# A change to a kernel

A Trainium2 kernel in Tile for eight cores. Each change is traced through the code before it is run; then its result is given, and at the end why.

## The inputs

From the reference program:

~~~python
D_MODEL = 1024
BATCH = 1
SEQ = 1024
DEPTH = 2
N_A_LAYERS = DEPTH // 2
N_B_LAYERS = DEPTH - N_A_LAYERS
MLSTM_HEADS = 8
MLSTM_QK_DIM = D_MODEL // 2 // MLSTM_HEADS
MLSTM_V_DIM = D_MODEL // MLSTM_HEADS
MLSTM_CHUNK = 64
MLSTM_SPLITS = [MLSTM_HEADS * MLSTM_QK_DIM, MLSTM_HEADS * MLSTM_QK_DIM, MLSTM_HEADS * MLSTM_V_DIM,
                MLSTM_HEADS * MLSTM_V_DIM, MLSTM_HEADS, MLSTM_HEADS]
MLSTM_IN = sum(MLSTM_SPLITS)
FOX_HEADS = 16
FOX_HEAD_DIM = D_MODEL // FOX_HEADS
FOX_BLOCK = 128
D_FF = 2816
CONV_WIDTH = 3
EPS = 1e-6
kernel_name = 'hybrid_mlstm_fox_yoco_trunk'
_drawn_inputs = setup_float32
def setup_float32(seed: int = 0) -> dict:
    key = jax.random.key(0)
    ks = jax.random.split(key, 24)
    D, H = D_MODEL, MLSTM_HEADS
    f32 = jnp.float32
    def nrm(k, shape, scale):
        return jax.random.normal(k, shape, f32) * scale
    def gain(k, shape):
        return 1.0 + 0.05 * jax.random.normal(k, shape, f32)
    x = jax.random.normal(ks[0], (BATCH, SEQ, D), f32)
    norm_mix_pre = gain(ks[1], (DEPTH, D))
    norm_mix_post = gain(ks[2], (DEPTH, D))
    norm_ffn_pre = gain(ks[3], (DEPTH, D))
    norm_ffn_post = gain(ks[4], (DEPTH, D))
    mlstm_w_in = nrm(ks[5], (N_A_LAYERS, D, MLSTM_IN), D ** -0.5)
    mlstm_b_gate = jnp.concatenate([
        nrm(ks[6], (N_A_LAYERS, H), 0.1),
        jax.random.uniform(ks[7], (N_A_LAYERS, H), f32, minval=3.0, maxval=6.0)], axis=-1)
    mlstm_norm = gain(ks[8], (N_A_LAYERS, H * MLSTM_V_DIM))
    mlstm_w_out = nrm(ks[9], (N_A_LAYERS, H * MLSTM_V_DIM, D), (H * MLSTM_V_DIM) ** -0.5)
    kv_norm = gain(ks[10], (D,))
    kv_w = nrm(ks[11], (D, 2 * D + FOX_HEADS), D ** -0.5)
    kv_b_f = jax.random.uniform(ks[12], (FOX_HEADS,), f32, minval=1.0, maxval=6.0)
    fox_w_qg = nrm(ks[13], (N_B_LAYERS, D, 2 * D), D ** -0.5)
    fox_w_out = nrm(ks[14], (N_B_LAYERS, D, D), D ** -0.5)
    ffn_w_up = nrm(ks[15], (DEPTH, D, 2 * D_FF), D ** -0.5)
    ffn_conv_w = nrm(ks[16], (DEPTH, CONV_WIDTH, 2 * D_FF), CONV_WIDTH ** -0.5)
    ffn_conv_b = nrm(ks[17], (DEPTH, 2 * D_FF), 0.02)
    ffn_w_down = nrm(ks[18], (DEPTH, D_FF, D), D_FF ** -0.5)
    return {'x': x, 'norm_mix_pre': norm_mix_pre, 'norm_mix_post': norm_mix_post,
            'norm_ffn_pre': norm_ffn_pre, 'norm_ffn_post': norm_ffn_post,
            'mlstm_w_in': mlstm_w_in, 'mlstm_b_gate': mlstm_b_gate, 'mlstm_norm': mlstm_norm,
            'mlstm_w_out': mlstm_w_out, 'kv_norm': kv_norm, 'kv_w': kv_w, 'kv_b_f': kv_b_f,
            'fox_w_qg': fox_w_qg, 'fox_w_out': fox_w_out, 'ffn_w_up': ffn_w_up,
            'ffn_conv_w': ffn_conv_w, 'ffn_conv_b': ffn_conv_b, 'ffn_w_down': ffn_w_down}
def setup_float32(seed=0):
    import zlib
    import numpy as np
    out = dict(_drawn_inputs(seed))
    spreads = {}
    factors = {}
    for name, (base, spread) in spreads.items():
        noise = np.random.default_rng([zlib.crc32(name.encode()), seed]).standard_normal(out[name].shape)
        drawn = base * np.exp(spread * noise) if base else spread * noise
        out[name] = __import__('jax').numpy.asarray(drawn.astype(out[name].dtype))
    for name, factor in factors.items():
        out[name] = (out[name] * factor).astype(out[name].dtype)
    return out
def setup_inputs():
    return {k: jnp.asarray(v).astype(jnp.bfloat16) for k, v in setup_float32(0).items()}
~~~

## The kernel

This version passes the check below. Parts that the changes do not touch are left out, as marked.

~~~python
from contextlib import ExitStack
from concourse import bass, mybir
F32 = mybir.dt.float32
BF = mybir.dt.bfloat16
ACT = mybir.ActivationFunctionType
ALU = mybir.AluOpType
AX = mybir.AxisListType
G8 = [list(range(8))]
EPS = 1e-6
D = 1024
NEG = -1.0e30
SEGS = ((0, 512), (512, 384), (896, 128))
NCH = 11
def input_shard_spec():
    c8 = ("core_a", "core_b", "hbm")
    return {"x": (None, c8, None), "mlstm_norm": (None, c8)}
def kernel(tc, ins, outs):
    nc = tc.nc
    pid = nc.partition_id()
    V, A, P, T, Y = nc.vector, nc.scalar, nc.gpsimd, nc.tensor, nc.sync
    sync_dep = mybir.DependencyInfo(mybir.DependencyClass.Sync, mybir.DependencyReason.DATA)
    with ExitStack() as es:
        cst = es.enter_context(tc.sbuf_pool(name="cst", bufs=1))
# ... lines 24 to 27 left out
        tmp = es.enter_context(tc.sbuf_pool(name="tmp", bufs=2))
        sml = es.enter_context(tc.sbuf_pool(name="sml", bufs=2))
# ... lines 30 to 32 left out
        def mm_tile(name):
            return mmp.tile([128, 1024], F32, name=name, tag="mm")
        def tp_tile(shape, dt, name):
            return tpp.tile(shape, dt, name=name, tag="tp")
        def rtile(shape, dt, name, off):
            return reg.tile(shape, dt, name=name, tag=name, offset=off)
        def r2tile(shape, dt, name, off):
            return rg2.tile(shape, dt, name=name, tag=name, offset=off)
        def after(inst, *deps):
            for d in deps:
                if d is not None:
                    tc.add_manual_dep(inst.ins, d.ins.name, sync_dep, reason="dma_gate")
            return inst
        A.preload_act_table_set("natural_log_exp_and_others")
        x_sb = cst.tile([128, D], BF, name="x_sb")
        Y.dma_start(out=x_sb[:], in_=ins["x"][0])
        nrow = cst.tile([40, 128], BF, name="nrow")
        A.dma_start(out=nrow[0:16, :], in_=ins["norm_mix_pre"].rearrange("l (k p) -> (l k) p", p=128))
        win = wts.tile([128, 8, 386], BF, name="win", tag="wqk")
# ... lines 52 to 59 left out
        bgb = cst.tile([128, 16], BF, name="bgb")
        Y.dma_start(out=bgb[:], in_=ins["mlstm_b_gate"][0:1, :].partition_broadcast(128))
        mnw = cst.tile([128, 128], BF, name="mnw")
        Y.dma_start(out=mnw[:], in_=ins["mlstm_norm"][0:1, :].partition_broadcast(128))
        ones = cst.tile([128, 128], F32, name="ones")
        V.memset(ones[:], 1.0)
        idf = cst.tile([128, 128], F32, name="idf")
        P.affine_select(idf[:], ones[:], pattern=[[-1, 128]], compare_op=ALU.is_equal, fill=0.0, base=0, channel_multiplier=1)
        idb = cst.tile([128, 128], BF, name="idb")
        V.tensor_copy(idb[:], idf[:])
        mhalf = cst.tile([128, 8], F32, name="mhalf")
        V.memset(mhalf[:], -0.5)
        def rstd(src, name):
            r = sml.tile([128, src.shape[-1]], F32, name=name)
            P.tensor_tensor(r[:], src, mhalf[:, 0 : src.shape[-1]], ALU.pow)
            return r
        def diag(r, name, r2=None):
            d = tmp.tile([128, 128], BF, name=name, tag=name)
            if r2 is None:
                V.tensor_scalar(d[:], idb[:], r, None, ALU.mult)
            else:
                V.tensor_scalar(d[:], idb[:], r, r2, ALU.mult, ALU.mult)
            return d
        def junk():
            return tmp.tile([128, 1024], BF, name="jk", tag="jk", bufs=1)
        def warm(n):
            w = tp_tile([128, 512], F32, "warm")
            for _ in range(n):
                T.matmul(w[:], idb[:], x_sb[:, 0:512], start=True, stop=True)
        def stats(proj, wb, name, xres=None):
            st = sml.tile([128, 3, 4], F32, name="st")
            V.memset(st[:, :, 3:4], 0.0)
            V.memset(st[:, 0, 3:4], EPS)
            yw = act.tile([128, D], BF, name=name + "yw", tag="yw")
            for q, (c, n) in enumerate(SEGS):
                sl = slice(c, c + n)
                y = proj(q)
                ys = tmp.tile([128, 512], BF, name="ys", tag="ys", bufs=1)
                A.copy(ys[:, 0:n], y)
                j = junk()
                A.activation(j[:, 0:n], y, ACT.Square, scale=1.0 / 32, accum_out=st[:, 0, q : q + 1])
                V.tensor_tensor(yw[:, sl], ys[:, 0:n], wb[:, sl], ALU.mult)
                if xres is None:
                    continue
                j = junk()
                A.activation(j[:, 0:n], yw[:, sl], ACT.Square, scale=1.0 / 32, accum_out=st[:, 1, q : q + 1])
                j = tmp.tile([128, 512], BF, name="jv", tag="jv", bufs=1)
                V.tensor_tensor_reduce(j[:, 0:n], yw[:, sl], xres[:, sl], 2.0 / D, 0.0, ALU.mult, ALU.add, st[:, 2, q : q + 1])
            sm = sml.tile([128, 3], F32, name="sm")
            k = 3 if xres is not None else 1
            V.tensor_reduce(sm[:, 0:k], st[:, 0:k, :], AX.X, ALU.add)
            return yw, sm
        def turned(xb, dB, yw=None, dA=None):
            hps = [tp_tile([128, 4, 128], F32, "hps") for _ in range(2)]
            for kt in range(8):
                sl = slice(kt * 128, kt * 128 + 128)
                o = hps[kt // 4][:, kt % 4, :]
                T.matmul(o, xb[:, sl], dB[:], start=True, stop=yw is None)
                if yw is not None:
                    T.matmul(o, yw[:, sl], dA[:], start=False, stop=True)
            return hps
        def post(proj, xres, xb, s0, wb, name):
            yw, sm = stats(proj, wb, name, xres)
            warm(12)
            r = rstd(sm[:, 0:1], "r1")
            u = sml.tile([128, 1], F32, name="u")
            V.scalar_tensor_tensor(u[:], sm[:, 1:2], r[:], sm[:, 2:3], ALU.mult, ALU.add)
            s1 = sml.tile([128, 1], F32, name="s1")
            V.scalar_tensor_tensor(s1[:], u[:], r[:], s0, ALU.mult, ALU.add)
            t1 = sml.tile([128, 1], F32, name="t1")
            V.tensor_scalar(t1[:], s1[:], 0.0, EPS, ALU.max, ALU.add)
            r2 = rstd(t1[:], "r2")
            dB = diag(r2[:], "dB")
            dA = diag(r[:], "dA", r2[:])
            return r, yw, s1, turned(xb, dB, yw, dA)
        def update(r, yw, xres, name):
            x1 = xres if name != "a" else act.tile([128, D], F32, name=name + "x", tag="xr")
            x1b = act.tile([128, D], BF, name=name + "xb", tag="xb")
            V.scalar_tensor_tensor(x1[:], yw[:], r[:], xres[:], ALU.mult, ALU.add)
            A.copy(x1b[:], x1[:])
            return x1, x1b
        def gather(hps, wcol):
            halls = [rtile([128, 8, 256], BF, f"hall{p}", p * 4096) for p in range(4)]
            srcs = [r2tile([128, 256], BF, f"hs{p}", 512 * p) for p in range(4)]
            if wcol is None:
                for p in range(2):
                    A.copy(srcs[p][:], hps[0][:, 2 * p : 2 * p + 2, :])
                    V.tensor_copy(srcs[2 + p][:], hps[1][:, 2 * p : 2 * p + 2, :])
            else:
                for p in range(2):
                    for q in range(2):
                        kt = 2 * p + q
                        A.activation(
                            srcs[p][:, q * 128 : q * 128 + 128], hps[0][:, kt, :], ACT.Copy, scale=ncol[:, wcol + kt : wcol + kt + 1]
                        )
                    V.tensor_tensor(
                        srcs[2 + p][:].rearrange("p (k t) -> p k t", k=2),
                        hps[1][:, 2 * p : 2 * p + 2, :],
                        ncol[:, wcol + 4 + 2 * p : wcol + 6 + 2 * p].unsqueeze(2).broadcast_to([128, 2, 128]),
                        ALU.mult,
                    )
            with tc.collective(replica_groups=G8, shared_outs=[h[:] for h in halls], sems=4) as cc:
                incs = []
                for p in range(4):
                    incs.append(
                        cc.remote_dma_broadcast_einops(halls[p][:], srcs[p][:], remote_sem=cc.sems[p], repeat="R p f -> S p R f")
                    )
                for p in range(4):
                    cc.wait_inc(cc.sems[p], incs[p], acquire=[halls[p][:]])
            return halls
        def hrhs(halls, kt, hf):
            o = (kt % 2) * 128
            return halls[kt // 2][:, 4 * hf : 4 * hf + 4, o : o + 128]
        def hlhs(halls, kt, r):
            o = (kt % 2) * 128
            return halls[kt // 2][:, r, o : o + 128]
        def a2a(dst, src):
            with tc.collective(replica_groups=G8, shared_outs=[dst], sems=1) as cc:
                n = cc.remote_dma_broadcast_einops(dst, src, remote_sem=cc.sems[0], rearrange="R p S f -> S p R f")
                cc.wait_inc(cc.sems[0], n, acquire=[dst])
        def out_proj(mixA, wo, then=None):
            def seg(q):
                c, n = SEGS[q]
                y = mm_tile("yo")
                for r in range(8):
                    m = T.matmul(y[:, 0:n], mixA[:, r, :], wo[:, r, c : c + n], start=r == 0, stop=r == 7)
                if q == 0 and then:
                    then(m)
                return y[:, 0:n]
            return seg
        def log_sigmoid(z, n, name):
            az = sml.tile([128, n], F32, name=name + "az")
            V.scalar_tensor_tensor(az[:], z, -1.0, z, ALU.mult, ALU.min)
            e = sml.tile([128, n], F32, name=name + "e")
            A.activation(e[:], az[:], ACT.Exp)
            A.activation(e[:], e[:], ACT.Ln, bias=ones[:, 0:1])
            lf = sml.tile([128, n], F32, name=name + "lf")
            V.scalar_tensor_tensor(lf[:], z, 0.0, e[:], ALU.min, ALU.subtract)
            return lf
        def cumsum(lf, nh, name):
            n = nh * 8
            cs = tp_tile([128, 2 * n], F32, name + "cs")
            T.matmul(cs[:, 0:n], utri[:], lf, start=True, stop=True)
            T.matmul(cs[:, n : 2 * n], ones[:], lf, start=True, stop=True)
            inc = sml.tile([128, nh, 9], F32, name=name + "inc")
            V.memset(inc[:, :, 0:1], 0.0)
            for h in range(nh):
                V.tensor_tensor_scan(inc[:, h, 1:9], ones[:, 0:8], cs[:, n + 8 * h : n + 8 * h + 8], 0.0, ALU.mult, ALU.add)
            F = sml.tile([128, nh, 8], F32, name=name + "F")
            V.tensor_tensor(F[:], cs[:, 0:n].rearrange("p (h b) -> p h b", b=8), inc[:, :, 0:8], ALU.add)
            return F
        def split3(src, dst, name):
            cur = src
            for k in range(3):
                V.tensor_copy(dst(k), cur)
                if k < 2:
                    nx = sml.tile(list(src.shape), F32, name=f"{name}r{k}")
                    V.tensor_tensor(nx[:], cur, dst(k), ALU.subtract)
                    cur = nx[:]
        PAIRS = {0: ((0, 1), (2, 3)), 1: ((0, 1), (2, 3), (4, 5), (6, 7))}
        def piece(i, hf):
            t0 = max(128 * i, 512 * hf)
            return t0, 512 * hf + 512 - t0
        j = junk()
        ss = sml.tile([128, 2], F32, name="ss")
        A.activation(j[:, 0:512], x_sb[:, 0:512], ACT.Square, scale=1.0 / 32, accum_out=ss[:, 0:1])
        jv = tmp.tile([128, 512], BF, name="jv", tag="jv", bufs=1)
        V.tensor_tensor_reduce(jv[:], x_sb[:, 512:1024], x_sb[:, 512:1024], 1.0 / D, 0.0, ALU.mult, ALU.add, ss[:, 1:2])
        t0e = sml.tile([128, 1], F32, name="t1")
        V.tensor_scalar(t0e[:], ss[:, 0:1], ss[:, 1:2], EPS, ALU.add, ALU.add)
        r0 = rstd(t0e[:], "r2")
        s0 = cst.tile([128, 1], F32, name="s0")
        V.tensor_add(s0[:], ss[:, 0:1], ss[:, 1:2])
        tpn = tp_tile([128, 40], BF, "tpn")
        T.transpose(tpn[:, 0:16], nrow[0:16, :], idb[:16, :16])
        ncol = cst.tile([128, 40], F32, name="ncol")
# ... lines 236 to 238 left out
        hps = turned(x_sb, dB)
        H = gather(hps, 0)
        warm(8)
        utri = cst.tile([128, 128], F32, name="utri")
        P.affine_select(utri[:], ones[:], pattern=[[1, 128]], compare_op=ALU.is_ge, fill=0.0, base=0, channel_multiplier=-1)
        mkp = cst.tile([128, 128], F32, name="mkp")
        V.tensor_scalar(mkp[:], utri[:], NEG, -NEG, ALU.mult, ALU.add)
        mktb = cst.tile([128, 128], BF, name="mktb")
        V.tensor_scalar(mktb[:], mkp[:], -1.0, None, ALU.mult)
        mkrb = cst.tile([128, 128], BF, name="mkrb")
# ... lines 249 to 251 left out
        sel24 = cst.tile([24, 8, 128], BF, name="sel24")
# ... lines 253 to 267 left out
        after(Y.dma_start(out=win[:, :, 128:256], in_=w_in[:, :, bass.ds(pid * 128 + 2048, 128)]), first_mm)
        wo = [wts.tile([128, 8, D], BF, name="wo0", tag="wo")]
        def load_wo(t, src, *dep):
            sv = src.rearrange("(r p) d -> p r d", p=128)
            for q in range(4):
                after(Y.dma_start(out=t[:, 2 * q : 2 * q + 2, :], in_=sv[:, 2 * q : 2 * q + 2, :]), *dep)
        def load_up(l, c, *dep):
            w = wts.tile([128, 8, 512], BF, name=f"wup{l}_{c}", tag=f"wup{c}")
            src = ins["ffn_w_up"][l].rearrange("(k p) c -> p k c", p=128)
            for gv in range(2):
                c0 = gv * 2816 + c * 256
                after(Y.dma_start(out=w[:, :, gv * 256 : gv * 256 + 256], in_=src[:, :, c0 : c0 + 256]), *dep)
            return w
        def load_down(l, c, *dep):
            w = rtile([128, 2, D], BF, f"wdn{l}_{c}", c * 4096)
            src = ins["ffn_w_down"][l].rearrange("(f p) d -> p f d", p=128)
            after(Y.dma_start(out=w[:], in_=src[:, 2 * c : 2 * c + 2, :]), *dep)
            return w
        wpost = []
        def load_wpost(nm, l, *dep):
            t = cst.tile([128, D], BF, name=f"{nm}{l}", tag="wpost", bufs=2)
            after(Y.dma_start(out=t[:], in_=ins[nm][l : l + 1, :].partition_broadcast(128)), *dep)
            wpost.append(t)
        load_wpost("norm_mix_post", 0)
        load_wo(wo[0], ins["mlstm_w_out"][0])
        wup = [[load_up(0, 0)]]
        cwr = act.tile([44, 2, 4, 128], BF, name="cwr", tag="yw")
        for l in range(2):
            Y.dma_start(out=cwr[:, l, 0:3, :], in_=ins["ffn_conv_w"][l].rearrange("j (t p) -> t j p", p=128))
            Y.dma_start(out=cwr[:, l, 3, :], in_=ins["ffn_conv_b"][l].rearrange("(t p) -> t p", p=128))
        bfx = cst.tile([128, 2], BF, name="bfx")
        Y.dma_start(out=bfx[:], in_=ins["kv_b_f"].rearrange("(o c) -> o c", o=1)[:, bass.ds(pid * 2, 2)].partition_broadcast(128))
        load_wpost("norm_ffn_post", 0)
        wup[0] += [load_up(0, 1)]
        wkq = wts.tile([128, 8, 514], BF, name="wkq", tag="wqk")
        kvw = ins["kv_w"].rearrange("(k p) c -> p k c", p=128)
        qgw = ins["fox_w_qg"][0].rearrange("(k p) c -> p k c", p=128)
        Y.dma_start(out=wkq[:, :, 0:128], in_=kvw[:, :, bass.ds(pid * 128, 128)])
        Y.dma_start(out=wkq[:, :, 128:256], in_=kvw[:, :, bass.ds(pid * 128 + 1024, 128)])
        Y.dma_start(out=wkq[:, :, 256:258], in_=kvw[:, :, bass.ds(pid * 2 + 2048, 2)])
        Y.dma_start(out=wkq[:, :, 258:386], in_=qgw[:, :, bass.ds(pid * 128 + 1024, 128)])
        Y.dma_start(out=wkq[:, :, 386:514], in_=qgw[:, :, bass.ds(pid * 128, 128)])
        wup[0] += [load_up(0, c) for c in range(2, 5)]
        mnh = cst.tile([128, 128], F32, name="mnh")
        sgw = r2tile([128, 8, 128], BF, "sgw", 6208)
        def o_proj(ops, rs):
            for r in rs:
                for kt in range(8):
                    T.matmul(ops[:, r % 4 * 128 : r % 4 * 128 + 128], hlhs(H, kt, r), win[:, kt, 128:256], start=kt == 0, stop=kt == 7)
        vaug = r2tile([128, 8, 130], BF, "vaug", 4096)
        V.memset(vaug[:, :, 128:129], 1.0)
        bgf = cst.tile([128, 2], F32, name="bgf")
        V.tensor_copy(bgf[:, 0:1], bgb[:, bass.ds(pid, 1)])
        V.tensor_copy(bgf[:, 1:2], bgb[:, bass.ds(pid + 8, 1)])
        gz = act.tile([128, 8, 2], F32, name="gz")
        for rg in range(2):
# ... lines 324 to 330 left out
        for rg in range(2):
            pv = vps[rg][:].rearrange("p (r c) -> p r c", c=256)
            A.copy(vaug[:, rg * 4 : rg * 4 + 4, 0:128], pv[:, :, 0:128])
        qT = rtile([64, D], BF, "qT", 24576)
        kT = rtile([64, D], BF, "kT", 26624)
        V.tensor_scalar(qT[:, 0:512], qk[0:64, 0:512], 0.125, None, ALU.mult)
        Ff = cumsum(lf[:], 1, "lm")
        o_proj(opa, (2, 3))
        ac = act.tile([128, 8], F32, name="ac")
        V.tensor_sub(ac[:], gz[:, :, 0], Ff[:, 0, :])
        a3 = sml.tile([128, 24], BF, name="a3")
        split3(ac[:], lambda k: a3[:, 8 * k : 8 * k + 8], "sa")
        atp = tp_tile([24, 128], BF, "atp")
        T.transpose(atp[:], a3[:], idb[:])
        opb = mm_tile("opb")
        o_proj(opb, (4, 5, 6, 7))
        aT = sml.tile([24, 128], BF, name="aT")
        V.tensor_copy(aT[:], atp[:])
        abc = mm_tile("abc")
        for b in range(8):
            T.matmul(abc[:, b * 128 : b * 128 + 128], sel24[:, b, :], aT[:], start=True, stop=True)
        Mb = rtile([128, D], F32, "Mb", 16384)
        for hf in range(2):
            sl = slice(hf * 512, hf * 512 + 512)
            V.tensor_tensor_scan(
                Mb[:, sl], ones[:, 0:1].broadcast_to([128, 512]), abc[:, sl], 0.0 if hf == 0 else Mb[:, 511:512], ALU.mult, ALU.max
            )
        A.copy(kT[:, 0:512], qk[64:128, 0:512])
        A.activation(qT[:, 512:1024], qk[0:64, 512:1024], ACT.Copy, scale=0.125)
        A.copy(kT[:, 512:1024], qk[64:128, 512:1024])
        th = junk()
        A.activation(th[:, 0:512], opa[:], ACT.Tanh, scale=0.5)
        A.activation(th[:, 512:1024], opb[:, 0:512], ACT.Tanh, scale=0.5)
        hsT = r2tile([128, 8, 128], BF, "hsT", 0)
        hsA = r2tile([128, 8, 128], BF, "hsA", 2048)
        where = [{}, {}]
        enm = act.tile([128, 8], F32, name="enm")
        def st_unit(hf, pi):
            ps = mm_tile("stp")
            dx = rtile([128, D], BF, f"dx{pi % 2}", 28672 + 2048 * (pi % 2))
            pt = rtile([128, D], BF, f"pt{hf}{pi}", 32768 + 2048 * (2 * hf + pi))
            o = 0
            for i in PAIRS[hf][pi]:
                t0, w = piece(i, hf)
                T.matmul(ps[:, o : o + w], kT[:, 128 * i : 128 * i + 128], qT[:, t0 : t0 + w], start=True, stop=True)
                A.activation(dx[:, o : o + w], Mb[:, t0 : t0 + w], ACT.Exp, bias=ac[:, i : i + 1], scale=-1.0)
                if 128 * i >= 512 * hf:
                    dd = dx[:, o : o + 128]
                    P.affine_select(dd, dd, pattern=[[1, 128]], compare_op=ALU.is_ge, fill=0.0, base=0, channel_multiplier=-1)
                where[hf][i] = (pt, o, t0)
                o += w
            V.tensor_tensor(pt[:, 0:o], ps[:, 0:o], dx[:, 0:o], ALU.mult)
        def exp_neg_m():
            mcp = tp_tile([128, 8], F32, "mcp")
            for b in range(8):
                T.matmul(mcp[:, b : b + 1], Mb[:, b * 128 : b * 128 + 128], idf[:, 0:1], start=True, stop=True)
            mt = sml.tile([128, 8], F32, name="mt")
            V.tensor_tensor(mt[:], Ff[:, 0, :], mcp[:], ALU.add)
            A.activation(enm[:], mt[:], ACT.Exp, scale=-1.0)
        def num(hf):
            nps = mm_tile("nps")
            for jj in range(4):
                jb = 4 * hf + jj
                for i in range(jb + 1):
                    pt, o, t0 = where[hf][i]
                    c = o + 128 * jb - t0
                    T.matmul(nps[:, jj * 256 : jj * 256 + 129], pt[:, c : c + 128], vaug[:, i, 0:129], start=i == 0, stop=i == jb)
            return nps
        def head_norm(hf, nps):
            nv = nps[:].rearrange("p (j c) -> p j c", c=256)
            ss4 = sml.tile([128, 4], F32, name="ss4")
            den = sml.tile([128, 4], F32, name="den")
            A.activation(den[:], nv[:, :, 128], ACT.Abs)
            for jj in range(4):
                j = junk()
                A.activation(j[:, 0:128], nv[:, jj, 0:128], ACT.Square, accum_out=ss4[:, jj : jj + 1])
            V.tensor_tensor(den[:], den[:], enm[:, 4 * hf : 4 * hf + 4], ALU.max)
            V.scalar_tensor_tensor(den[:], den[:], EPS, den[:], ALU.mult, ALU.mult)
            V.scalar_tensor_tensor(den[:], ss4[:], 1.0 / 128, den[:], ALU.mult, ALU.add)
            return rstd(den[:], "r4")
        def head_out(hf, nps, ff):
            nv = nps[:].rearrange("p (j c) -> p j c", c=256)
            hs = tmp.tile([128, 4, 128], BF, name="hs", tag="ho")
            tpt = tp_tile([128, 512], BF, "hst")
            for jj in range(4):
                V.scalar_tensor_tensor(hs[:, jj, :], nv[:, jj, 0:128], ff[:, jj : jj + 1], sgw[:, 4 * hf + jj, :], ALU.mult, ALU.mult)
            for jj in range(4):
                T.transpose(tpt[:, jj * 128 : jj * 128 + 128], hs[:, jj, :], idb[:])
            for g in range(2):
                A.copy(hsT[:, 4 * hf + 2 * g : 4 * hf + 2 * g + 2, :], tpt[:, g * 256 : g * 256 + 256].rearrange("p (j c) -> p j c", c=128))
        st_unit(0, 0)
        st_unit(0, 1)
        V.tensor_scalar(mnh[:], mnw[:], 0.5, None, ALU.mult)
        V.scalar_tensor_tensor(
            sgw[:], th[:].rearrange("p (r c) -> p r c", c=128), 1.0, mnh[:].unsqueeze(1).broadcast_to([128, 8, 128]), ALU.add, ALU.mult
        )
        st_unit(1, 0)
        exp_neg_m()
        n0 = num(0)
        st_unit(1, 1)
        st_unit(1, 2)
        st_unit(1, 3)
        f0 = head_norm(0, n0)
        n1 = num(1)
        f1 = head_norm(1, n1)
        head_out(0, n0, f0)
        head_out(1, n1, f1)
        A.preload_act_table_set("gelu_apprx_tanh_and_others")
        a2a(hsA[:], hsT[:])
        tpn = tp_tile([128, 40], BF, "tpn")
        T.transpose(tpn[:], nrow[:], idb[:40, :40])
        V.tensor_copy(ncol[:, 16:40], tpn[:, 16:40])
        cw = []
        for l in range(2):
            c = cst.tile([128, 4, 44], F32, name=f"cw{l}")
            cwp = tp_tile([128, 4, 44], BF, "cwp")
            for g in range(4):
                T.transpose(cwp[:, g, :], cwr[:, l, g, :], idb[:44, :44])
            V.tensor_copy(c[:], cwp[:])
            cw.append(c)
        for kt in range(8):
            V.tensor_scalar(wkq[:, kt, 0:258], wkq[:, kt, 0:258], ncol[:, 32 + kt : 33 + kt], None, ALU.mult)
            V.tensor_scalar(wkq[:, kt, 258:514], wkq[:, kt, 258:514], ncol[:, 8 + kt : 9 + kt], None, ALU.mult)
        hal = act.tile([128, 9, 16], BF, name="hal")
        V.memset(hal[:, 0:1, :], 0.0)
        def ffn(hps, l, wcol, name, mid, upd):
            hb = act.tile([128, 8, 2], BF, name=name + "hb", tag="hb")
            for g in range(2):
                V.tensor_tensor(
                    hb[:, 4 * g : 4 * g + 4, :],
                    hps[g][:, :, 126:128],
                    ncol[:, wcol + 4 * g : wcol + 4 * g + 4].unsqueeze(2).broadcast_to([128, 4, 2]),
                    ALU.mult,
                )
            with tc.collective(replica_groups=G8, shared_outs=[hal[:, 1:9, :]], sems=1) as cc:
                n = cc.remote_dma_broadcast_einops(
                    hal[:, 1:9, :], hb[:].rearrange("p k t -> p (k t)"), remote_sem=cc.sems[0], repeat="R p f -> S p R f"
                )
                cc.wait_inc(cc.sems[0], n, acquire=[hal[:, 1:9, :]])
            hT = r2tile([128, 8, 130], BF, name + "hT", 5632)
            V.tensor_tensor(
                hT[:, 4:8, 2:130], hps[1][:], ncol[:, wcol + 4 : wcol + 8].unsqueeze(2).broadcast_to([128, 4, 128]), ALU.mult
            )
            for kt in range(4):
                A.activation(hT[:, kt, 2:130], hps[0][:, kt, :], ACT.Copy, scale=ncol[:, wcol + kt : wcol + kt + 1])
            res = upd()
            halo = V.tensor_copy(hT[:, :, 0:2], hal[:, bass.ds(pid, 1), :].rearrange("p o (k t) -> p (o k) t", t=2))
            mid(halo)
            gall = r2tile([128, 22, 128], BF, name + "g", 0)
            def gate(c, ys):
                gl = tmp.tile([128, 2, 128], F32, name="gl", tag="gl")
                A.activation(gl[:], ys[0][:], ACT.Gelu_apprx_tanh)
                (V if c == NCH - 1 else P).tensor_tensor(gall[:, 2 * c : 2 * c + 2, :], gl[:], ys[1][:], ALU.mult)
            prev = None
            for c in range(NCH):
                u = mm_tile("up")
                w = wup[l][c]
                for gv in range(2):
                    for q in range(2):
# ... lines 490 to 494 left out
                ys = [tmp.tile([128, 2, 128], F32, name=f"cy{gv}", tag=f"cy{gv}") for gv in range(2)]
                for gv in range(2):
                    y = ys[gv]
                    us = tmp.tile([128, 2, 130], F32, name=f"us{gv}", tag=f"us{gv}")
# ... lines 499 to 519 left out
            def seg(q):
                c, n = SEGS[q]
                y2 = mm_tile("ydn")
                for f in range(22):
                    T.matmul(y2[:, 0:n], gall[:, f, :], wdn[l][f // 2][:, f % 2, c : c + n], start=f == 0, stop=f == 21)
                return y2[:, 0:n]
            return seg, res
        wdn = []
        def mid0(halo):
            wup[0] += [load_up(0, c, halo) for c in range(7, NCH)]
            wdn.append([load_down(0, c, halo) for c in range(NCH)])
            wo.append(wts.tile([128, 8, D], BF, name="wo1", tag="wo"))
            load_wpost("norm_mix_post", 1)
            load_wo(wo[1], ins["fox_w_out"][0], halo)
        def mid1(halo):
            load_wpost("norm_ffn_post", 1)
            wdn.append([load_down(1, c, halo) for c in range(NCH)])
        warm(8)
        r, yw, s1, hps = post(out_proj(hsA, wo[0], lambda m: wup[0].extend([load_up(0, c, m) for c in (5, 6)])), x_sb, x_sb, s0[:], wpost[0], "a")
        y1, (x1, x1b) = ffn(hps, 0, 16, "f0", mid0, lambda: update(r, yw, x_sb, "a"))
        r, yw, s2, hps = post(y1, x1, x1b, s1[:], wpost[1], "b")
        H = gather(hps, None)
        warm(9)
        x2, x2b = update(r, yw, x1, "b")
        vps = [mm_tile("vps0"), mm_tile("vps1")]
        kps = mm_tile("kps")
        first_mm = None
        for kt in range(8):
            for r_ in range(8):
                c0 = (r_ % 4) * 256
                m = T.matmul(vps[r_ // 4][:, c0 : c0 + 130], hlhs(H, kt, r_), wkq[:, kt, 128:258], start=kt == 0 and c0 % 512 == 0, stop=kt == 7 and c0 % 512 > 0)
                first_mm = first_mm or m
            for hf in range(2):
                T.matmul(kps[:, hf * 512 : hf * 512 + 512], wkq[:, kt, 0:128], hrhs(H, kt, hf), start=kt == 0, stop=kt == 7)
        wup.append([load_up(1, c, first_mm) for c in range(NCH)])
        va2 = r2tile([128, 8, 2, 66], BF, "va2", 4096)
        V.memset(va2[:, :, :, 64:65], 2.0)
        bfxf = cst.tile([128, 2], F32, name="bfxf")
        V.tensor_copy(bfxf[:], bfx[:])
        c6 = act.tile([128, 8, 2, 32], BF, name="c6")
        V.memset(c6[:], 0.0)
        c6v = c6[:].rearrange("p b h c -> p h b c")
        fz = act.tile([128, 2, 8], F32, name="fz")
# ... lines 563 to 570 left out
        kTh = [rtile([99, D], BF, f"kTh{h}", 16384 + 2048 * h) for h in range(2)]
        qTh = [[rtile([99, 512], BF, f"qTh{h}{hf}", 20480 + 1024 * (2 * h + hf)) for hf in range(2)] for h in range(2)]
        for h in range(2):
            P.memset(kTh[h][64:96, :], 0.0)
            P.memset(kTh[h][64:65, :], 1.0)
            for hf in range(2):
                P.memset(qTh[h][hf][64:96, :], 0.0)
                P.memset(qTh[h][hf][96:99, :], 1.0)
        qps = [tp_tile([128, 512], F32, "qps0")]
        def q_proj(hf, kts):
            for kt in kts:
                T.matmul(qps[hf][:, 0:512], wkq[:, kt, 386:514], hrhs(H, kt, hf), start=kt == 0, stop=kt == 7)
        q_proj(0, range(5))
        lf2 = log_sigmoid(fz[:].rearrange("p h b -> p (h b)"), 16, "lx")
        A.copy(kTh[0][0:64, 0:512], kps[0:64, 0:512])
        Cc = cumsum(lf2[:], 2, "lx")
        q_proj(0, range(5, 8))
        qps.append(mm_tile("qps1"))
        q_proj(1, range(8))
        for rg in range(2):
            pv = vps[rg][:].rearrange("p (r c) -> p r c", c=256)
            for h in range(2):
                A.copy(va2[:, 4 * rg : 4 * rg + 4, h, 0:64], pv[:, :, h * 64 : h * 64 + 64])
        A.activation(qTh[0][0][0:64, :], qps[0][0:64, :], ACT.Copy, scale=0.125)
        sg = r2tile([128, 8, 128], BF, "sgx", 6208)
        gps = mm_tile("gps")
        def g_proj(rs):
            for r_ in rs:
                for kt in range(8):
                    T.matmul(gps[:, r_ * 128 : r_ * 128 + 128], hlhs(H, kt, r_), wkq[:, kt, 258:386], start=kt == 0, stop=kt == 7)
        nC = sml.tile([128, 2, 8], F32, name="nC")
        V.tensor_scalar(nC[:], Cc[:], -1.0, None, ALU.mult)
        split3(nC[:], lambda k: c6v[:, :, :, k], "sc")
        ctp = tp_tile([35, 1024], BF, "ctp")
        for b in range(8):
            T.transpose(ctp[:, b * 128 : b * 128 + 128], c6[:, b, :, :].rearrange("p h c -> p (h c)")[:, 0:35], idb[:])
        V.tensor_copy(kTh[1][0:64, 0:512], kps[64:128, 0:512])
        V.tensor_scalar(qTh[1][0][0:64, :], qps[0][64:128, :], 0.125, None, ALU.mult)
        for hf in range(2):
            sl = slice(hf * 512, hf * 512 + 512)
            A.copy(kTh[0][96:99, sl], ctp[0:3, sl])
            V.tensor_copy(kTh[1][96:99, sl], ctp[32:35, sl])
            if hf == 0:
                A.copy(kTh[0][0:64, 512:1024], kps[0:64, 512:1024])
                A.activation(kTh[1][0:64, 512:1024], kps[64:128, 512:1024], ACT.Copy)
        A.activation(qTh[0][1][0:64, :], qps[1][0:64, 0:512], ACT.Copy, scale=0.125)
        V.tensor_scalar(qTh[1][1][0:64, :], qps[1][64:128, 0:512], 0.125, None, ALU.mult)
        def pass1(h, hf):
            mx = sml.tile([128, 4], F32, name="mx")
            def block(jj):
                jb = 4 * hf + jj
                ps = mm_tile("s1")
                w = 128 * jb + 128
                for c0 in range(0, w, 512):
                    cn = min(512, w - c0)
                    last = c0 + cn == w
                    T.matmul(
                        ps[:, c0 : c0 + cn], qTh[h][hf][:, 128 * jj : 128 * jj + 128], kTh[h][:, c0 : c0 + cn], start=True, stop=not last
                    )
                    if last:
                        T.matmul(ps[:, w - 128 : w], idb[:], mkrb[:], start=False, stop=True)
                V.tensor_reduce(mx[:, jj : jj + 1], ps[:, 0:w], AX.X, ALU.max)
            def rows():
                nmb = sml.tile([128, 4], BF, name="nmb")
                V.tensor_scalar(nmb[:], mx[:], -1.0, None, ALU.mult)
                mr = tp_tile([128, 512], F32, "mr")
                for jj in range(4):
                    T.matmul(mr[64:65, jj * 128 : jj * 128 + 128], nmb[:, jj : jj + 1], idb[:], start=True, stop=True)
                A.copy(qTh[h][hf][64:65, :], mr[64:65, :])
            return [lambda jj=jj: block(jj) for jj in range(4)], rows
        og = [tmp.tile([128, 4, 128], BF, name=f"og{hf}", tag="ho") for hf in range(2)]
# ... lines 642 to 658 left out
        def pv(h, hf):
            op = tp_tile([128, 4, 66], F32, "op")
            for jj in range(4):
                jb = 4 * hf + jj
                for i in range(jb + 1):
                    pt, o, t0 = where2[h, hf, i]
                    c = o + 128 * jb - t0
                    T.matmul(op[:, jj, 0:65], pt[:, c : c + 128], va2[:, i, h, 0:65], start=i == 0, stop=i == jb)
            rs = sml.tile([128, 4], F32, name="rs")
            V.reciprocal(rs[:], op[:, :, 64])
            for jj in range(4):
                V.scalar_tensor_tensor(
                    og[hf][:, jj, h * 64 : h * 64 + 64], op[:, jj, 0:64], rs[:, jj : jj + 1], sg[:, 4 * hf + jj, h * 64 : h * 64 + 64], ALU.mult, ALU.mult
                )
        def turn(hf):
            tpt = tp_tile([128, 512], BF, "ogt")
            for jj in range(4):
                T.transpose(tpt[:, jj * 128 : jj * 128 + 128], og[hf][:, jj, :], idb[:])
            A.copy(ogT[:, 4 * hf : 4 * hf + 4, :], tpt[:].rearrange("p (j c) -> p j c", c=128))
        (a00, r00), (a10, r10), (a01, r01), (a11, r11) = pass1(0, 0), pass1(1, 0), pass1(0, 1), pass1(1, 1)
        b00, b10, b01, b11 = pass2(0, 0), pass2(1, 0), pass2(0, 1), pass2(1, 1)
        def g_out():
            th = junk()
            A.activation(th[:], gps[:], ACT.Tanh, scale=0.5)
            P.tensor_scalar(sg[:].rearrange("p r c -> p (r c)"), th[:], 1.0, None, ALU.add)
        gch = [lambda k=k: g_proj((2 * k, 2 * k + 1)) for k in range(4)]
        order = [a00[0], a00[1], gch[0], a00[2], a00[3], gch[1], a10[0], a10[1], r00, gch[2], a10[2], a10[3], gch[3], g_out]
        order += [a01[0], b00[0], r10, a01[1], b00[1], a01[2], b10[0], a01[3], b10[1]]
        order += [a11[0], r01, lambda: pv(0, 0), a11[1], b01[0], a11[2], b01[1], lambda: pv(1, 0), a11[3], b01[2], b01[3]]
        order += [lambda: turn(0), r11, b11[0], b11[1], lambda: pv(0, 1), b11[2], b11[3], lambda: pv(1, 1), lambda: turn(1)]
        for step in order:
            step()
        A.preload_act_table_set("gelu_apprx_tanh_and_others")
        ogA = r2tile([128, 8, 128], BF, "ogA", 2048)
        a2a(ogA[:], ogT[:])
        warm(8)
        r, yw, s3, hps = post(out_proj(ogA, wo[1]), x2, x2b, s2[:], wpost[2], "c")
        y3, (x3, _) = ffn(hps, 1, 24, "f1", mid1, lambda: update(r, yw, x2, "c"))
        yw, sm = stats(y3, wpost[3], "l")
        r = rstd(sm[:, 0:1], "r1")
        outv = outs[0][0].rearrange("(r p) f -> p r f", p=128)
        fins = [rtile([128, 8, 512], BF, f"fin{p}", 8192 * p) for p in range(2)]
        xo = act.tile([128, D], BF, name="xo", tag="xb")
        for p in range(2):
# ... lines 703 to 716 left out
~~~

## The check

Each version is built for the chip and then run in the instruction-level simulator with its race detector on. The run must end, and the outputs must be finite and agree with the reference within bounds. A version can fail by a data race, a semaphore race, a deadlock, NaN or inf, wrong values, a read of memory that it has not written, or a refusal by the build. The simulator fills memory that was never written with NaN and refuses most reads of bytes that still belong to an earlier tile. Tile gives a tile its slot at its first write; tiles of one tag take their slots in the order in which the code first writes them, while other ready work may be reordered; a deadlock over slots is found when the kernel is built.

## Change 1, to the kernel above

~~~diff
--- before.py
+++ after.py
@@ -101,9 +101,12 @@
                 V.tensor_tensor(yw[:, sl], ys[:, 0:n], wb[:, sl], ALU.mult)
                 if xres is None:
                     continue
-                j = junk()
-                A.activation(j[:, 0:n], yw[:, sl], ACT.Square, scale=1.0 / 32, accum_out=st[:, 1, q : q + 1])
                 j = tmp.tile([128, 512], BF, name="jv", tag="jv", bufs=1)
+                if q == 2:
+                    j2 = junk()
+                    A.activation(j2[:, 0:n], yw[:, sl], ACT.Square, scale=1.0 / 32, accum_out=st[:, 1, q : q + 1])
+                else:
+                    V.tensor_tensor_reduce(j[:, 0:n], yw[:, sl], yw[:, sl], 1.0 / D, 0.0, ALU.mult, ALU.add, st[:, 1, q : q + 1])
                 V.tensor_tensor_reduce(j[:, 0:n], yw[:, sl], xres[:, sl], 2.0 / D, 0.0, ALU.mult, ALU.add, st[:, 2, q : q + 1])
             sm = sml.tile([128, 3], F32, name="sm")
             k = 3 if xres is not None else 1
@@ -118,9 +121,11 @@
                 if yw is not None:
                     T.matmul(o, yw[:, sl], dA[:], start=False, stop=True)
             return hps
-        def post(proj, xres, xb, s0, wb, name):
+        def post(proj, xres, xb, s0, wb, name, fill=None):
             yw, sm = stats(proj, wb, name, xres)
-            warm(12)
+            if fill:
+                fill()
+            warm(10)
             r = rstd(sm[:, 0:1], "r1")
             u = sml.tile([128, 1], F32, name="u")
             V.scalar_tensor_tensor(u[:], sm[:, 1:2], r[:], sm[:, 2:3], ALU.mult, ALU.add)
@@ -307,7 +312,7 @@
         Y.dma_start(out=wkq[:, :, 256:258], in_=kvw[:, :, bass.ds(pid * 2 + 2048, 2)])
         Y.dma_start(out=wkq[:, :, 258:386], in_=qgw[:, :, bass.ds(pid * 128 + 1024, 128)])
         Y.dma_start(out=wkq[:, :, 386:514], in_=qgw[:, :, bass.ds(pid * 128, 128)])
-        wup[0] += [load_up(0, c) for c in range(2, 5)]
+        wup[0] += [load_up(0, c) for c in range(2, 4)]
         mnh = cst.tile([128, 128], F32, name="mnh")
         sgw = r2tile([128, 8, 128], BF, "sgw", 6208)
         def o_proj(ops, rs):
@@ -342,13 +347,15 @@
         split3(ac[:], lambda k: a3[:, 8 * k : 8 * k + 8], "sa")
         atp = tp_tile([24, 128], BF, "atp")
         T.transpose(atp[:], a3[:], idb[:])
-        opb = mm_tile("opb")
-        o_proj(opb, (4, 5, 6, 7))
         aT = sml.tile([24, 128], BF, name="aT")
         V.tensor_copy(aT[:], atp[:])
         abc = mm_tile("abc")
         for b in range(8):
             T.matmul(abc[:, b * 128 : b * 128 + 128], sel24[:, b, :], aT[:], start=True, stop=True)
+        opb = mm_tile("opb")
+        o_proj(opb, (4, 5, 6, 7))
+        tpn = tp_tile([128, 40], BF, "tpn")
+        T.transpose(tpn[:], nrow[:], idb[:40, :40])
         Mb = rtile([128, D], F32, "Mb", 16384)
         for hf in range(2):
             sl = slice(hf * 512, hf * 512 + 512)
@@ -358,7 +365,7 @@
         A.copy(kT[:, 0:512], qk[64:128, 0:512])
         A.activation(qT[:, 512:1024], qk[0:64, 512:1024], ACT.Copy, scale=0.125)
         A.copy(kT[:, 512:1024], qk[64:128, 512:1024])
-        th = junk()
+        th = act.tile([128, D], BF, name="th", tag="xr")
         A.activation(th[:, 0:512], opa[:], ACT.Tanh, scale=0.5)
         A.activation(th[:, 512:1024], opb[:, 0:512], ACT.Tanh, scale=0.5)
         hsT = r2tile([128, 8, 128], BF, "hsT", 0)
@@ -381,82 +388,91 @@
                 o += w
             V.tensor_tensor(pt[:, 0:o], ps[:, 0:o], dx[:, 0:o], ALU.mult)
         def exp_neg_m():
-            mcp = tp_tile([128, 8], F32, "mcp")
-            for b in range(8):
-                T.matmul(mcp[:, b : b + 1], Mb[:, b * 128 : b * 128 + 128], idf[:, 0:1], start=True, stop=True)
-            mt = sml.tile([128, 8], F32, name="mt")
-            V.tensor_tensor(mt[:], Ff[:, 0, :], mcp[:], ALU.add)
-            A.activation(enm[:], mt[:], ACT.Exp, scale=-1.0)
+            md = rtile([128, 8, 128], F32, "md", 20480)
+            P.tensor_tensor(
+                md[:], Mb[:].rearrange("p (j c) -> p j c", c=128), idf[:].unsqueeze(1).broadcast_to([128, 8, 128]), ALU.mult
+            )
+            def rest():
+                mt = sml.tile([128, 8], F32, name="mt")
+                V.tensor_reduce(mt[:], md[:], AX.X, ALU.add)
+                V.tensor_tensor(mt[:], Ff[:, 0, :], mt[:], ALU.add)
+                A.activation(enm[:], mt[:], ACT.Exp, scale=-1.0)
+            return rest
         def num(hf):
-            nps = mm_tile("nps")
+            nps = [mm_tile("nps")] if hf == 0 else [mm_tile("npa"), mm_tile("npb")]
             for jj in range(4):
                 jb = 4 * hf + jj
                 for i in range(jb + 1):
                     pt, o, t0 = where[hf][i]
                     c = o + 128 * jb - t0
-                    T.matmul(nps[:, jj * 256 : jj * 256 + 129], pt[:, c : c + 128], vaug[:, i, 0:129], start=i == 0, stop=i == jb)
+                    T.matmul(nps[jj // 2 if hf else 0][:, jj * 256 : jj * 256 + 129], pt[:, c : c + 128], vaug[:, i, 0:129], start=i == 0, stop=i == jb)
             return nps
         def head_norm(hf, nps):
-            nv = nps[:].rearrange("p (j c) -> p j c", c=256)
             ss4 = sml.tile([128, 4], F32, name="ss4")
             den = sml.tile([128, 4], F32, name="den")
-            A.activation(den[:], nv[:, :, 128], ACT.Abs)
             for jj in range(4):
+                nv = nps[jj // 2 if hf else 0][:].rearrange("p (j c) -> p j c", c=256)
                 j = junk()
                 A.activation(j[:, 0:128], nv[:, jj, 0:128], ACT.Square, accum_out=ss4[:, jj : jj + 1])
+                if jj == 1 or jj == 3:
+                    A.activation(den[:, jj - 1 : jj + 1], nv[:, jj - 1 : jj + 1, 128], ACT.Abs)
             V.tensor_tensor(den[:], den[:], enm[:, 4 * hf : 4 * hf + 4], ALU.max)
             V.scalar_tensor_tensor(den[:], den[:], EPS, den[:], ALU.mult, ALU.mult)
             V.scalar_tensor_tensor(den[:], ss4[:], 1.0 / 128, den[:], ALU.mult, ALU.add)
             return rstd(den[:], "r4")
         def head_out(hf, nps, ff):
-            nv = nps[:].rearrange("p (j c) -> p j c", c=256)
             hs = tmp.tile([128, 4, 128], BF, name="hs", tag="ho")
             tpt = tp_tile([128, 512], BF, "hst")
             for jj in range(4):
+                nv = nps[jj // 2 if hf else 0][:].rearrange("p (j c) -> p j c", c=256)
                 V.scalar_tensor_tensor(hs[:, jj, :], nv[:, jj, 0:128], ff[:, jj : jj + 1], sgw[:, 4 * hf + jj, :], ALU.mult, ALU.mult)
             for jj in range(4):
                 T.transpose(tpt[:, jj * 128 : jj * 128 + 128], hs[:, jj, :], idb[:])
-            for g in range(2):
-                A.copy(hsT[:, 4 * hf + 2 * g : 4 * hf + 2 * g + 2, :], tpt[:, g * 256 : g * 256 + 256].rearrange("p (j c) -> p j c", c=128))
+            tv = tpt[:].rearrange("p (j c) -> p j c", c=128)
+            if hf == 0:
+                V.tensor_copy(hsT[:, 0:4, :], tv)
+                return None
+            return A.copy(hsT[:, 4:8, :], tv)
         st_unit(0, 0)
         st_unit(0, 1)
+        m_rest = exp_neg_m()
+        st_unit(1, 0)
+        n0 = num(0)
+        st_unit(1, 1)
+        st_unit(1, 2)
+        st_unit(1, 3)
+        m_rest()
+        f0 = head_norm(0, n0)
         V.tensor_scalar(mnh[:], mnw[:], 0.5, None, ALU.mult)
         V.scalar_tensor_tensor(
             sgw[:], th[:].rearrange("p (r c) -> p r c", c=128), 1.0, mnh[:].unsqueeze(1).broadcast_to([128, 8, 128]), ALU.add, ALU.mult
         )
-        st_unit(1, 0)
-        exp_neg_m()
-        n0 = num(0)
-        st_unit(1, 1)
-        st_unit(1, 2)
-        st_unit(1, 3)
-        f0 = head_norm(0, n0)
         n1 = num(1)
+        head_out(0, n0, f0)
         f1 = head_norm(1, n1)
-        head_out(0, n0, f0)
-        head_out(1, n1, f1)
+        ev = head_out(1, n1, f1)
         A.preload_act_table_set("gelu_apprx_tanh_and_others")
         a2a(hsA[:], hsT[:])
-        tpn = tp_tile([128, 40], BF, "tpn")
-        T.transpose(tpn[:], nrow[:], idb[:40, :40])
+        wup[0] += [load_up(0, c, ev) for c in (4, 5)]
         V.tensor_copy(ncol[:, 16:40], tpn[:, 16:40])
-        cw = []
-        for l in range(2):
-            c = cst.tile([128, 4, 44], F32, name=f"cw{l}")
-            cwp = tp_tile([128, 4, 44], BF, "cwp")
-            for g in range(4):
-                T.transpose(cwp[:, g, :], cwr[:, l, g, :], idb[:44, :44])
-            V.tensor_copy(c[:], cwp[:])
-            cw.append(c)
         for kt in range(8):
             V.tensor_scalar(wkq[:, kt, 0:258], wkq[:, kt, 0:258], ncol[:, 32 + kt : 33 + kt], None, ALU.mult)
             V.tensor_scalar(wkq[:, kt, 258:514], wkq[:, kt, 258:514], ncol[:, 8 + kt : 9 + kt], None, ALU.mult)
+        cw = []
+        def conv_cols():
+            for l in range(2):
+                c = cst.tile([128, 4, 44], F32, name=f"cw{l}")
+                cwp = tp_tile([128, 4, 44], BF, "cwp")
+                for g in range(4):
+                    T.transpose(cwp[:, g, :], cwr[:, l, g, :], idb[:44, :44])
+                V.tensor_copy(c[:], cwp[:])
+                cw.append(c)
         hal = act.tile([128, 9, 16], BF, name="hal")
         V.memset(hal[:, 0:1, :], 0.0)
         def ffn(hps, l, wcol, name, mid, upd):
             hb = act.tile([128, 8, 2], BF, name=name + "hb", tag="hb")
             for g in range(2):
-                V.tensor_tensor(
+                gate_dma = V.tensor_tensor(
                     hb[:, 4 * g : 4 * g + 4, :],
                     hps[g][:, :, 126:128],
                     ncol[:, wcol + 4 * g : wcol + 4 * g + 4].unsqueeze(2).broadcast_to([128, 4, 2]),
@@ -473,9 +489,10 @@
             )
             for kt in range(4):
                 A.activation(hT[:, kt, 2:130], hps[0][:, kt, :], ACT.Copy, scale=ncol[:, wcol + kt : wcol + kt + 1])
+            warm(6)
+            halo = V.tensor_copy(hT[:, :, 0:2], hal[:, bass.ds(pid, 1), :].rearrange("p o (k t) -> p (o k) t", t=2))
             res = upd()
-            halo = V.tensor_copy(hT[:, :, 0:2], hal[:, bass.ds(pid, 1), :].rearrange("p o (k t) -> p (o k) t", t=2))
-            mid(halo)
+            mid(gate_dma)
             gall = r2tile([128, 22, 128], BF, name + "g", 0)
             def gate(c, ys):
                 gl = tmp.tile([128, 2, 128], F32, name="gl", tag="gl")
@@ -526,7 +543,7 @@
             return seg, res
         wdn = []
         def mid0(halo):
-            wup[0] += [load_up(0, c, halo) for c in range(7, NCH)]
+            wup[0] += [load_up(0, c, halo) for c in range(6, NCH)]
             wdn.append([load_down(0, c, halo) for c in range(NCH)])
             wo.append(wts.tile([128, 8, D], BF, name="wo1", tag="wo"))
             load_wpost("norm_mix_post", 1)
@@ -535,7 +552,7 @@
             load_wpost("norm_ffn_post", 1)
             wdn.append([load_down(1, c, halo) for c in range(NCH)])
         warm(8)
-        r, yw, s1, hps = post(out_proj(hsA, wo[0], lambda m: wup[0].extend([load_up(0, c, m) for c in (5, 6)])), x_sb, x_sb, s0[:], wpost[0], "a")
+        r, yw, s1, hps = post(out_proj(hsA, wo[0]), x_sb, x_sb, s0[:], wpost[0], "a", conv_cols)
         y1, (x1, x1b) = ffn(hps, 0, 16, "f0", mid0, lambda: update(r, yw, x_sb, "a"))
         r, yw, s2, hps = post(y1, x1, x1b, s1[:], wpost[1], "b")
         H = gather(hps, None)
@@ -586,12 +603,11 @@
         Cc = cumsum(lf2[:], 2, "lx")
         q_proj(0, range(5, 8))
         qps.append(mm_tile("qps1"))
-        q_proj(1, range(8))
+        q_proj(1, range(4))
         for rg in range(2):
             pv = vps[rg][:].rearrange("p (r c) -> p r c", c=256)
             for h in range(2):
                 A.copy(va2[:, 4 * rg : 4 * rg + 4, h, 0:64], pv[:, :, h * 64 : h * 64 + 64])
-        A.activation(qTh[0][0][0:64, :], qps[0][0:64, :], ACT.Copy, scale=0.125)
         sg = r2tile([128, 8, 128], BF, "sgx", 6208)
         gps = mm_tile("gps")
         def g_proj(rs):
@@ -604,17 +620,18 @@
         ctp = tp_tile([35, 1024], BF, "ctp")
         for b in range(8):
             T.transpose(ctp[:, b * 128 : b * 128 + 128], c6[:, b, :, :].rearrange("p h c -> p (h c)")[:, 0:35], idb[:])
+        q_proj(1, range(4, 8))
         V.tensor_copy(kTh[1][0:64, 0:512], kps[64:128, 0:512])
-        V.tensor_scalar(qTh[1][0][0:64, :], qps[0][64:128, :], 0.125, None, ALU.mult)
-        for hf in range(2):
-            sl = slice(hf * 512, hf * 512 + 512)
-            A.copy(kTh[0][96:99, sl], ctp[0:3, sl])
-            V.tensor_copy(kTh[1][96:99, sl], ctp[32:35, sl])
-            if hf == 0:
-                A.copy(kTh[0][0:64, 512:1024], kps[0:64, 512:1024])
-                A.activation(kTh[1][0:64, 512:1024], kps[64:128, 512:1024], ACT.Copy)
+        A.copy(kTh[0][0:64, 512:1024], kps[0:64, 512:1024])
+        A.copy(kTh[0][96:99, 0:512], ctp[0:3, 0:512])
+        V.tensor_copy(kTh[1][96:99, 0:512], ctp[32:35, 0:512])
+        A.copy(kTh[0][96:99, 512:1024], ctp[0:3, 512:1024])
+        V.tensor_copy(kTh[1][96:99, 512:1024], ctp[32:35, 512:1024])
         A.activation(qTh[0][1][0:64, :], qps[1][0:64, 0:512], ACT.Copy, scale=0.125)
-        V.tensor_scalar(qTh[1][1][0:64, :], qps[1][64:128, 0:512], 0.125, None, ALU.mult)
+        A.activation(kTh[1][0:64, 512:1024], kps[64:128, 512:1024], ACT.Copy)
+        A.activation(qTh[1][1][0:64, :], qps[1][64:128, 0:512], ACT.Copy, scale=0.125)
+        A.activation(qTh[0][0][0:64, :], qps[0][0:64, :], ACT.Copy, scale=0.125)
+        A.activation(qTh[1][0][0:64, :], qps[0][64:128, :], ACT.Copy, scale=0.125)
         def pass1(h, hf):
             mx = sml.tile([128, 4], F32, name="mx")
             def block(jj):
@@ -681,11 +698,11 @@
             th = junk()
             A.activation(th[:], gps[:], ACT.Tanh, scale=0.5)
             P.tensor_scalar(sg[:].rearrange("p r c -> p (r c)"), th[:], 1.0, None, ALU.add)
-        gch = [lambda k=k: g_proj((2 * k, 2 * k + 1)) for k in range(4)]
-        order = [a00[0], a00[1], gch[0], a00[2], a00[3], gch[1], a10[0], a10[1], r00, gch[2], a10[2], a10[3], gch[3], g_out]
-        order += [a01[0], b00[0], r10, a01[1], b00[1], a01[2], b10[0], a01[3], b10[1]]
-        order += [a11[0], r01, lambda: pv(0, 0), a11[1], b01[0], a11[2], b01[1], lambda: pv(1, 0), a11[3], b01[2], b01[3]]
-        order += [lambda: turn(0), r11, b11[0], b11[1], lambda: pv(0, 1), b11[2], b11[3], lambda: pv(1, 1), lambda: turn(1)]
+        g = [lambda k=k: g_proj((k,)) for k in range(8)]
+        order = [g[0], g[1], a01[0], g[2], a01[1], g[3], a01[2], g[4], a01[3], g[5], a11[0], r01, g[6], a11[1], g[7], g_out, b01[0]]
+        order += [a11[2], b01[1], a11[3], b01[2], a00[0], r11, b01[3], a00[1], b11[0], a00[2], b11[1], a00[3], lambda: pv(0, 1)]
+        order += [b11[2], r00, a10[0], b11[3], a10[1], b00[0], a10[2], b00[1], a10[3], lambda: pv(1, 1), r10, lambda: pv(0, 0)]
+        order += [b10[0], b10[1], lambda: turn(1), lambda: pv(1, 0), lambda: turn(0)]
         for step in order:
             step()
         A.preload_act_table_set("gelu_apprx_tanh_and_others")
~~~

### Trace

1. The diff, hunk by hunk.
   - `stats`: for q 0 and 1 the squares of `yw` move from ScalarE to VectorE, through `jv`.
   - `post`: gains `fill`; `warm(10)`.
   - `wup[0]` loads: regrouped, with gates `ev` and `gate_dma`.
   - mLSTM: `abc` goes before `opb`, `tpn` is transposed earlier (tag `tp`), and `th` moves to tag `xr`.
   - `exp_neg_m`: uses `md` (region offset 20480) in place of PSUM `mcp`.
   - `num(1)`: takes two `mm` tiles. `head_norm` and `head_out` index them.
   - `conv_cols`: postponed into `post`.
   - `ffn`: `warm(6)`, with `halo` before `upd()`.
   - FoX: `q_proj(1)` is split, copies move to ScalarE, and `order` is rewritten.

2. `stats`. The scale `1.0 / D` equals (1/32)^2, and `st[:, 1, q]` still gets columns 0 and 1 from VectorE and 2 from ScalarE. Column 3 is memset. `j` is written twice by VectorE and never read, and Tile tracks that write after write. `sm[:, 1]` has the same value.

3. Weight list. Appended are 0; 1; 2, 3; 4, 5; then 6 to 10 in `mid0`. That is 11 entries in order, and `mid` runs before the loop that reads `wup[l][c]`. `ev` is the `A.copy` returned for hf=1; `gate_dma` is the last `V.tensor_tensor` on `hb`. Both are instructions, as `after` needs. An earlier gate could let `load_down` overwrite live region bytes, but `after` adds an edge and removes none, so Tile's own overlap waits remain.

4. PSUM counts. The `mm` tag must hold `vps0`, `vps1`, `kps` together, at two banks each. Two `hps` of one bank need two `tp` slots. 3x2+2 = 8 banks, the whole of PSUM as the Trainium skill gives it.

5. `tp` in the mLSTM: `opa` (until the first Tanh), `lmcs`, `atp`, `tpn`, `hst`, `hst`. Does `tpn`, now held until `V.tensor_copy(ncol[:, 16:40], ...)`, starve `head_out`? `hst` of hf=0 takes the slot of `opa`, freed by the Tanh; hf=1 takes it again after `V.tensor_copy(hsT[:, 0:4, :], tv)`. No cycle. `nrow` has no printed write between the old and new transpose positions.

6. `mm` order: `abc`, `opb`, stp(0,0), stp(0,1), stp(1,0), `nps`, three stp, `npa`, `npb`, then `yo`. With `qk`, `abc`, `opb` holding three slots, stp(0,0) needs one back. The scans free `abc`, the Tanh frees `opb` and the copies free `qk`; none waits for stp. While `nps` is held, three stp pass through two slots, each freed by its `pt` multiply. `npa` and `npb` then take both. `nps` is freed by `head_out(0)`.

7. `num(1)` indexing. jj=0,1 write `npa` columns 0 to 384; jj=2,3 write `npb` columns 512 to 896. `head_norm` at jj=1 reads `nv[:, 0:2, 128]` of `npa`, at jj=3 `nv[:, 2:4, 128]` of `npb`. Those are columns 128, 384, 640, 896, all written. The unwritten halves are never read.

8. `md`. It spans 20480 to 24575, between `Mb` (ending at 20479) and `qT` (from 24576). GpSimd reads `Mb` and `idf`, both SBUF, which it may. `Mb` is finite (scan seeded with 0.0), so off-diagonal products are zero and the row sum yields column 128j+p at partition p, the value the old matmul picked out. `enm` is written by `m_rest()` before `head_norm(0)`.

9. `th` in tag `xr`: bf16, 2048 bytes, below the fp32 `ax` of 4096. `sgw` reads it before `update` first writes `ax`. It is no longer exposed to the `junk()` calls that now precede `sgw`.

10. `conv_cols` after `stats`. `cwr` has tag `yw`, and `stats` first writes `yw` before the transposes that read `cwr` last. Is that a slot deadlock if the tag has one slot (the line for `act` is left out)? Suppose one slot. The `yw` multiply of q=0 waits for the release of `cwr`. `ys` has one buffer, so ScalarE stops at the copy for q=1.

11. TensorE is not behind that wait: `yo` for q=0, 1, 2 takes three `mm` slots, all free since `n0`, `npa`, `npb` are consumed. The next PE work, `T.transpose(cwp[:, g, :], cwr[:, l, g, :], ...)`, needs `cwr`, `idb` and a `tp` slot, none depending on `yw`. Two `cwp` fit in two `tp` slots once the earlier `warm` tile is finished. So `cwr` is released and `yw` follows. Code order of first writes (`cwr`, `yw`) is kept. The wait costs time but closes no cycle, because TensorE is not behind it. `cw` is filled before `ffn`.

12. `ffn`. `warm(6)` follows every printed reader of both `hps` tiles, so its slot frees. `halo` waits for a collective that needs only `hb`, issued earlier on every core; `upd()` after it feeds nothing that the collective awaits.

13. FoX preparation. `qps[1]` gets kt 0 to 3, then 4 to 7, one accumulation group in its own bank. `ctp` takes the slot of `lxcs` while `qps[0]` is held; the `qps[0]` copies come before the first `mr`. The new ScalarE reads of `qps[...][64:128]` into partitions 0 to 63 are PSUM reads and SBUF bf16 writes, legal there. Every row of `kTh` and `qTh` is still covered: 0:64, memset 64:96, and 96:99.

14. `order`. a01, a11, a00, a10 each complete before r01, r11, r00, r10. Each r precedes its b list: b01 after r01, b11 after r11, b00 after r00, b10 after r10. pv(0,1), pv(1,1), pv(0,0), pv(1,0) follow their last b, and both turns follow both pv. All 16 a, 12 b and 8 g appear once. `mx` has two buffers: `mx00` starts after r01, `mx10` after r00, so two at most are live. `g_out` precedes every `pv`.

15. The `pass2` offsets are left out. If some `pt` overlapped, the new order would have to wait for a `pv`; the printed lines show no cycle.

16. Weighing: no fault was found. The riskiest new access is the first write of `yw` while `cwr` may own its slot. It is closed by the transposes in `conv_cols`, which need nothing from `yw`. The unseen `pass2` offsets are the remaining doubt. The forecast is a pass.

Verdict before the run: it passes the check (chance of passing: 82 in 100).

### Result

The version passed the check.

## Why change 1 passed

A near version deadlocked:

~~~text
concourse.bass_interp.DeadlockException: Deadlock detected!
Tile jk_568 (needed by I-569, InstActivation from kernel.py::416) is waiting for a slot of tag 'jk' (without tag= or offset=, a tile's tag is its name) of pool 'tmp' (bufs=1); all of that tag's slots are held by jk_487.
If the tiles on a line above must be live at the same time, raise bufs= for their tag or give some of them another tag.
Core 0, ins I-571, InstActivation from kernel.py::416 deadlocked waiting for instruction I-569, InstActivation from kernel.py::416 to start in instruction I-571
[cut]
~~~

From that version to this one:

~~~diff
--- before.py
+++ after.py
@@ -366,5 +366,5 @@
         A.activation(qT[:, 512:1024], qk[0:64, 512:1024], ACT.Copy, scale=0.125)
         A.copy(kT[:, 512:1024], qk[64:128, 512:1024])
-        th = junk()
+        th = act.tile([128, D], BF, name="th", tag="xr")
         A.activation(th[:, 0:512], opa[:], ACT.Tanh, scale=0.5)
         A.activation(th[:, 512:1024], opb[:, 0:512], ACT.Tanh, scale=0.5)
~~~

It holds because `th` no longer uses the one-buffer tag `jk`. The change moves the reader of `th`, the `sgw` product (`th[:].rearrange(...)`), to after `f0 = head_norm(0, n0)`. `head_norm` calls `j = junk()` once per `jj`, each a first write of a new `jk` tile.

In the near version `th = junk()` holds that single slot until `sgw` has read it. The `junk()` tiles inside `head_norm(0, n0)` need the slot earlier in code, on ScalarE, while `sgw` comes after `head_norm`'s VectorE work on `den`, which needs those ScalarE results. So the reader that would free the slot stands behind work that needs it. The message says this: a `jk` tile wanted by an `InstActivation` waits, "all of that tag's slots are held by jk_487". The message names no variable, but `jk_487` is `th`: line 416 is the Square in `head_norm`, and if `th` is number 487, counting the tiles and instructions that follow in code order makes the first `jk` tile of `head_norm(0, n0)` number 568. The one differing line is `th`'s allocation, and with it moved the version passes.

The line that keeps it right is `th = act.tile([128, D], BF, name="th", tag="xr")`. The next printed user of `xr` is the fp32 `x1` in `update`, written long after `sgw`. In the kernel before the change `th = junk()` was safe because `sgw` was written before `head_norm`. The rule comes from the message, from code order of first writes and from the code order of VectorE's work, in which `sgw` comes after the work on `den`.

On a chip. No chip run of this version is shown, and a pass in the simulator leaves that open.

The trace in hindsight. Step 9 decided it, in one sentence: `th` is "no longer exposed to the `junk()` calls that now precede `sgw`"; it did not follow the cycle through. Step 16 ranks another access as riskiest, "the first write of `yw` while `cwr` may own its slot", which the pass clears for the simulator.

Step 5 is unsupported in one place: "hf=1 takes it again" assumes a fixed slot that the unprinted `tp` pool does not show. Step 14's "All 16 a, 12 b and 8 g" recounts correctly: 16, 2+2+4+4, 8. Step 4's eight banks rest on pool lines left out, step 10 on the unseen `act` line, step 15 on the unseen `pass2`. The pass settles the doubts on `cwr`, `tpn` and the `pt` offsets for the simulator.

To carry over. When a change moves the last reader of a tile past other first writes of the same one-buffer tag, check whether that reader waits on work that needs the slot.
